# A change to a kernel

A Trainium2 kernel in Tile for eight cores. Each change is traced through the code before it is run; then its result is given, and at the end why.

## The inputs

From the reference program:

~~~python
D_MODEL = 1024
BATCH = 1
SEQ = 1024
DEPTH = 1
HEAD_DIM = 128
HEADS_PER_GROUP = 4
DILATION_GROUPS = ((128, 1), (512, 4), (2048, 16))
N_GROUPS = 3
ATT_WIDTH = HEADS_PER_GROUP * HEAD_DIM
QKV_WIDTH = N_GROUPS * ATT_WIDTH
BAND_BLOCK = 128
LRU_WIDTH = D_MODEL
LRU_BLOCKS = 16
LRU_BLOCK_DIM = LRU_WIDTH // LRU_BLOCKS
CONV_WIDTH = 4
LRU_C = 8.0
N_BRANCHES = 2
NORM_EPS = 1e-6
NEG_INF = -1e30
SPLIT_SIZES = (QKV_WIDTH, QKV_WIDTH, QKV_WIDTH, ATT_WIDTH, LRU_WIDTH, LRU_WIDTH, N_BRANCHES * D_MODEL)
IN_WIDTH = 3 * QKV_WIDTH + ATT_WIDTH + 2 * LRU_WIDTH + N_BRANCHES * D_MODEL
kernel_name = "hybrid_dilated_attn_rglru_block"
_drawn_inputs = setup_float32
def setup_float32(seed: int = 0) -> dict:
    key = jax.random.key(0)
    ks = jax.random.split(key, 20)
    f32 = jnp.float32
    nrm = lambda k, shape, s: jax.random.normal(k, shape, f32) * s
    u = jax.random.uniform(ks[13], (DEPTH, LRU_WIDTH), f32, 0.9, 0.999)
    a_base = u ** (1.0 / LRU_C)
    lru_lambda = jnp.log(a_base) - jnp.log1p(-a_base)
    return {
        "x": nrm(ks[0], (BATCH, SEQ, D_MODEL), 1.0),
        "c": nrm(ks[1], (BATCH, D_MODEL), 1.0),
        "w_mod": nrm(ks[2], (DEPTH, D_MODEL, 3 * D_MODEL), 0.5 * D_MODEL ** -0.5),
        "b_mod": nrm(ks[3], (DEPTH, 3 * D_MODEL), 0.01),
        "g_pre": 1.0 + nrm(ks[4], (DEPTH, D_MODEL), 0.05),
        "w_in": nrm(ks[5], (DEPTH, D_MODEL, IN_WIDTH), D_MODEL ** -0.5),
        "conv_w": nrm(ks[6], (DEPTH, CONV_WIDTH, LRU_WIDTH), CONV_WIDTH ** -0.5),
        "conv_b": nrm(ks[7], (DEPTH, LRU_WIDTH), 0.01),
        "w_rg": nrm(ks[8], (DEPTH, LRU_BLOCKS, LRU_BLOCK_DIM, LRU_BLOCK_DIM), LRU_BLOCK_DIM ** -0.5),
        "b_rg": nrm(ks[9], (DEPTH, LRU_WIDTH), 0.01),
        "w_ig": nrm(ks[10], (DEPTH, LRU_BLOCKS, LRU_BLOCK_DIM, LRU_BLOCK_DIM), LRU_BLOCK_DIM ** -0.5),
        "b_ig": nrm(ks[11], (DEPTH, LRU_WIDTH), 0.01),
        "lru_lambda": lru_lambda,
        "w_pa": nrm(ks[14], (DEPTH, ATT_WIDTH, D_MODEL), ATT_WIDTH ** -0.5),
        "w_pb": nrm(ks[15], (DEPTH, LRU_WIDTH, D_MODEL), LRU_WIDTH ** -0.5),
        "w_o": nrm(ks[16], (DEPTH, D_MODEL, D_MODEL), D_MODEL ** -0.5),
        "g_post": 1.0 + nrm(ks[17], (DEPTH, D_MODEL), 0.05),
    }
def setup_float32(seed=0):
    import zlib
    import numpy as np
    out = dict(_drawn_inputs(seed))
    spreads = {}
    factors = {'b_mod': 4.248,
     'g_pre': 3.398,
     'conv_b': 6.839,
     'b_rg': 64.0,
     'b_ig': 58.432,
     'g_post': 4.083}
    for name, (base, spread) in spreads.items():
        noise = np.random.default_rng([zlib.crc32(name.encode()), seed]).standard_normal(out[name].shape)
        drawn = base * np.exp(spread * noise) if base else spread * noise
        out[name] = __import__('jax').numpy.asarray(drawn.astype(out[name].dtype))
    for name, factor in factors.items():
        out[name] = (out[name] * factor).astype(out[name].dtype)
    return out
def setup_inputs():
    return {k: jnp.asarray(v).astype(jnp.bfloat16) for k, v in setup_float32(0).items()}
~~~

## The kernel

This version passes the check below.

~~~python
import concourse.bass as bass
from concourse.libnrt import PhysicalAddress, get_dma_mask_from_physical, logical_to_physical_core_id
from concourse import mybir
F32 = mybir.dt.float32
BF = mybir.dt.bfloat16
AF = mybir.ActivationFunctionType
ALU = mybir.AluOpType
AX = mybir.AxisListType
MESH = ("core_a", "core_b", "hbm")
GROUPS = [list(range(8))]
NEG = -1.0e30
EPS = 1e-6
SCALE = 128.0 ** -0.5
def input_shard_spec():
    return {
        "w_mod": (None, None, MESH),
        "b_mod": (None, MESH),
        "conv_w": (None, None, MESH),
        "conv_b": (None, MESH),
        "w_rg": (None, MESH, None, None),
        "w_ig": (None, MESH, None, None),
        "b_rg": (None, MESH),
        "b_ig": (None, MESH),
        "lru_lambda": (None, MESH),
    }
def kernel(tc, ins, outs):
    nc = tc.nc
    out = outs[0]
    x = ins["x"][0]
    w_in = ins["w_in"][0]
    w_mod = ins["w_mod"][0]
    from contextlib import ExitStack
    with ExitStack() as es:
        es.enter_context(nc.allow_low_precision(reason="bf16 activations"))
        es.enter_context(nc.allow_non_contiguous_dma(reason="weight column slices"))
        dpool = es.enter_context(tc.tile_pool(name="dpool", bufs=1, space=bass.MemoryType.DRAM))
        cst = es.enter_context(tc.sbuf_pool(name="cst", bufs=1))
        wp = es.enter_context(tc.sbuf_pool(name="wp", bufs=1))
        act = es.enter_context(tc.sbuf_pool(name="act", bufs=1))
        tmp = es.enter_context(tc.sbuf_pool(name="tmp", bufs=2))
        ps = es.enter_context(tc.psum_pool(name="ps", bufs=6))
        pacc = es.enter_context(tc.psum_pool(name="pacc", bufs=1))
        E = mybir.EngineType
        es.enter_context(tc.manual_schedule(engines={E.PE, E.Activation, E.DVE, E.Pool, E.SP}))
        def bank(name="mm"):
            return ps.tile([128, 512], F32, tag="bank", name=name)
        c_sb = cst.tile([128, 8], BF, name="c_sb")
        nc.sync.dma_start(out=c_sb[:], in_=ins["c"][0].rearrange("(p k) -> p k", k=8))
        wmod_sb = wp.tile([128, 8, 384], BF, name="wmod_sb", tag="wmod")
        nc.sync.dma_start(out=wmod_sb[:], in_=w_mod.rearrange("(p k) c -> p k c", k=8))
        bmod_sb = cst.tile([1, 384], BF, name="bmod_sb")
        gp8 = cst.tile([8, 128], BF, name="gp8")
        rank_sp = nc.sync.partition_id()
        head = rank_sp // 2
        par_sp = rank_sp % 2
        xv = x.rearrange("(t i two) d -> two t i d", i=128, two=2)
        x_sb = []
        for t in range(4):
            if t % 2 == 0:
                xp = act.tile([128, 2, 1024], BF, name=f"x_{t}", tag=f"x{t}")
            xt = xp[:, t % 2]
            nc.sync.dma_start(out=xt, in_=xv[bass.ds(par_sp, 1), t, :, :].rearrange("o i d -> (o i) d"))
            x_sb.append(xt)
            if t == 1:
                nc.sync.dma_start(out=bmod_sb[:], in_=ins["b_mod"][:, :])
                nc.sync.dma_start(out=gp8[:], in_=ins["g_pre"][0].rearrange("(k p) -> k p", p=128))
        wv = w_in.rearrange("(k p) c -> p k c", p=128)
        def load_cols(name, idx_expr, hold=False, tag=None):
            t = wp.tile([128, 8, 128], BF, name=name, tag=tag or name)
            if hold:
                nc.gpsimd.memset(t[0:1, 0, 0:1], 0.0)
            nc.sync.dma_start(out=t[:], in_=wv[:, :, bass.ds(idx_expr * 128, 128)])
            return t
        nc.scalar.preload_act_table_set("natural_log_exp_and_others")
        ident = cst.tile([128, 128], BF, name="ident")
        nc.gpsimd.memset(ident[:], 1.0)
        nc.gpsimd.affine_select(
            out=ident[:], in_=ident[:], compare_op=ALU.is_equal, fill=0.0, base=0, pattern=[[-1, 128]], channel_multiplier=1
        )
        identf = cst.tile([128, 128], F32, name="identf")
        nc.gpsimd.tensor_copy(identf[:], ident[:])
        ones_bf = cst.tile([128, 128], BF, name="ones_bf")
        nc.vector.memset(ones_bf[:], 1.0)
        zero = cst.tile([128, 384], BF, name="zero")
        nc.vector.memset(zero[:], 0.0)
        epst = cst.tile([128, 1], F32, name="epst")
        nc.vector.memset(epst[:], EPS)
        u_sb = act.tile([128, 1028], F32, name="u_sb")
        nc.vector.memset(u_sb[:, 0:4], 0.0)
        wgate = cst.tile([128, 2, 128], BF, name="wgate")
        nc.vector.memset(wgate[:], 0.0)
        gp24 = cst.tile([24, 128], BF, name="gp24")
        nc.vector.memset(gp24[:], 0.0)
        modall = cst.tile([24, 128], F32, name="modall")
        hT_oth = act.tile([128, 8, 512], BF, name="hT_oth", tag="hTo")
        kv_oth = act.tile([128, 1024], BF, name="kv_oth")
        gR = act.tile([128, 8, 256], BF, name="gR")
        lruR = act.tile([128, 8, 128], BF, name="lruR")
        attR = act.tile([128, 8, 64], BF, name="attR")
        es2 = es.enter_context(ExitStack())
        cc = es2.enter_context(
            tc.collective(
                replica_groups=GROUPS, sems=8,
                shared_outs=[modall[:], hT_oth[:], kv_oth[:], gR[:], lruR[:], attR[:]],
            )
        )
        se = cst.tile([128, 3, 8], F32, name="se")
        nc.scalar.activation(out=se[:, 0], in_=c_sb[:], func=AF.Exp, scale=-1.0)
        nc.vector.tensor_scalar(out=se[:, 1], in0=se[:, 0], scalar1=1e30, scalar2=1.0, op0=ALU.min, op1=ALU.add)
        nc.vector.reciprocal(out=se[:, 2], in_=se[:, 1])
        sc_bf = cst.tile([128, 8], BF, name="sc_bf")
        nc.vector.tensor_mul(out=sc_bf[:], in0=se[:, 2], in1=c_sb[:])
        warm = bank("warm")
        for i_ in range(12):
            nc.tensor.matmul(warm[:, 0:384], lhsT=ones_bf[:], rhs=zero[:], start=True, stop=True)
        pmod = bank("pmod")
        for k in range(8):
            nc.tensor.matmul(pmod[0:1, 0:384], lhsT=sc_bf[:, k : k + 1], rhs=wmod_sb[:, k], start=(k == 0), stop=(k == 7))
        for i_ in range(5):
            nc.tensor.matmul(warm[:, 0:384], lhsT=ones_bf[:], rhs=zero[:], start=True, stop=True)
        modrow = cst.tile([1, 384], F32, name="modrow")
        nc.vector.tensor_add(out=modrow[:], in0=pmod[0:1, 0:384], in1=bmod_sb[:])
        inc = cc.remote_dma_broadcast_einops(
            modall[:], modrow[:], remote_sem=cc.sems[0], repeat="R o (w f) -> S (R o w) f", sizes={"w": 3}
        )
        cc.wait_inc(cc.sems[0], inc, acquire=[modall[:]])
        w_q, w_k, w_v = {}, {}, {}
        w_k[0] = load_cols("wk0", head + 12, hold=True)
        w_v[0] = load_cols("wv0", head + 24)
        w_q[0] = load_cols("wq0", head)
        w_u = load_cols("wu", rank_sp + 40)
        lrows = cst.tile([8, 128], BF, name="lrows")
        nc.sync.dma_start(out=lrows[0:4, :], in_=ins["conv_w"][0])
        for i_, nm in enumerate(("conv_b", "b_rg", "b_ig", "lru_lambda")):
            nc.sync.dma_start(out=lrows[4 + i_ : 5 + i_, :], in_=ins[nm][:, :])
        ss = tmp.tile([128, 5], F32, name="ss")
        sqp = [(0, 0, 1024), (2, 0, 1024), (3, 0, 512), (1, 0, 1024), (3, 512, 1024)]
        for i_, (t, lo, hi) in enumerate(sqp):
            junk = tmp.tile([128, 1024], BF, name="junk", tag="junk" if i_ < 3 else "junkd", bufs=2 if i_ < 3 else 1)
            if i_ < 3:
                nc.scalar.activation(
                    out=junk[:, 0 : hi - lo], in_=x_sb[t][:, lo:hi], func=AF.Square, accum_out=ss[:, (0, 2, 3)[i_] : (1, 3, 4)[i_]]
                )
            else:
                nc.vector.scalar_tensor_tensor(
                    out=junk[:, 0 : hi - lo], in0=x_sb[t][:, lo:hi], scalar=1.0, in1=x_sb[t][:, lo:hi], op0=ALU.mult,
                    op1=ALU.mult, accum_out=ss[:, (1 if i_ == 3 else 4) : (2 if i_ == 3 else 5)],
                )
        nc.vector.tensor_add(out=ss[:, 3:4], in0=ss[:, 3:4], in1=ss[:, 4:5])
        ls = tmp.tile([128, 4], F32, name="ls")
        nc.scalar.activation(out=ls[:], in_=ss[:, 0:4], func=AF.Ln, scale=1.0 / 1024, bias=epst[:])
        rs = tmp.tile([128, 4], F32, name="rs")
        nc.scalar.activation(out=rs[:], in_=ls[:], func=AF.Exp, scale=-0.5)
        pcol = bank("pcol")
        nc.tensor.matmul(pcol[:, 0:8], lhsT=gp8[:], rhs=ident[0:8, 0:8], start=True, stop=True)
        pmt = bank("pmt")
        nc.tensor.matmul(pmt[:, 0:24], lhsT=modall[:], rhs=identf[0:24, 0:24], start=True, stop=True)
        pmv = pmt[:, 0:24].rearrange("p (w r) -> p w r", w=3)
        for i_ in range(9):
            nc.tensor.matmul(warm[:, 0:384], lhsT=ones_bf[:], rhs=zero[:], start=True, stop=True)
        gcol = cst.tile([128, 8], F32, name="gcol")
        nc.vector.tensor_copy(gcol[:], pcol[:, 0:8])
        shift = cst.tile([128, 8], F32, name="shift")
        gs = cst.tile([128, 8], F32, name="gs")
        nc.vector.tensor_copy(shift[:], pmv[:, 0])
        nc.vector.scalar_tensor_tensor(out=gs[:], in0=pmv[:, 1], scalar=1.0, in1=gcol[:], op0=ALU.add, op1=ALU.mult)
        hT_own = act.tile([128, 8, 512], BF, name="hT_own", tag="hTw")
        diags = []
        for t in range(4):
            dg = tmp.tile([128, 128], BF, name="dg", bufs=4)
            nc.vector.tensor_scalar(out=dg[:], in0=ident[:], scalar1=rs[:, t : t + 1], scalar2=None, op0=ALU.mult)
            diags.append(dg)
        for k in range(8):
            pt = bank("pt")
            for t in range(4):
                nc.tensor.matmul(
                    pt[:, 128 * t : 128 * t + 128], lhsT=x_sb[t][:, 128 * k : 128 * k + 128], rhs=diags[t][:],
                    start=True, stop=True,
                )
            dst = hT_own[:, k]
            if k % 2 == 0:
                nc.scalar.activation(out=dst, in_=pt[:], func=AF.Identity, scale=gs[:, k : k + 1], bias=shift[:, k : k + 1])
            else:
                nc.vector.tensor_scalar(
                    out=dst, in0=pt[:], scalar1=gs[:, k : k + 1], scalar2=shift[:, k : k + 1], op0=ALU.mult, op1=ALU.add
                )
        hTs = (hT_own, hT_oth)
        def proj(w, half, name):
            p = bank(name)
            for k in range(8):
                nc.tensor.matmul(p[:], lhsT=w[:, k], rhs=hTs[half][:, k], start=(k == 0), stop=(k == 7))
            return p
        def vproj(g, name):
            p = bank(name)
            for b in range(4):
                for k in range(8):
                    hk = hT_own[:, k]
                    l = hk[:, 128 * b : 128 * b + 128] if g == 0 else gorder(hk, 1)[:, b // 2, b % 2]
                    nc.tensor.matmul(p[:, 128 * b : 128 * b + 128], lhsT=l, rhs=w_v[g][:, k], start=(k == 0), stop=(k == 7))
            return p
        def gorder(ap, g):
            if g == 1:
                return ap.rearrange("p (b i s) -> p s b i", b=2, s=2)
            if g == 2:
                return ap.rearrange("p (l m e) -> p m e l", m=4, e=2)
            return ap
        def gshape(ap, g):
            if g == 1:
                return ap.rearrange("p (s b i) -> p s b i", b=2, s=2)
            if g == 2:
                return ap.rearrange("p (m e l) -> p m e l", m=4, e=2)
            return ap
        kv_own = act.tile([128, 1024], BF, name="kv_own")
        p = proj(w_k[0], 0, "pk0")
        nc.vector.tensor_copy(kv_own[:, 0:512], p[:])
        p = vproj(0, "pv0")
        nc.scalar.activation(out=kv_own[:, 512:1024], in_=p[:], func=AF.Copy)
        for arm in tc.SwitchCoreId([mybir.EngineType.Pool], n=128):
            dst = PhysicalAddress.from_phys(logical_to_physical_core_id(arm.logical ^ 1, arm.node_id_4), node_id=arm.node_id_4)
            to = dict(pid=dst.pnc, routing_id=dst.rid, dma_engine_mask=get_dma_mask_from_physical(arm.pa.phys, dst.phys))
            for i_ in range(2):
                cc.remote_dma(hT_oth[:, 4 * i_ : 4 * i_ + 4], hT_own[:, 4 * i_ : 4 * i_ + 4], remote_sem=cc.sems[1], **to)
        cc.wait_inc(cc.sems[1], 32, acquire=[hT_oth[:]])
        w_q[1] = load_cols("wq1", head + 4, hold=True)
        w_k[1] = load_cols("wk1", head + 16)
        w_q[2] = load_cols("wq2", head + 8)
        w_k[2] = load_cols("wk2", head + 20)
        for n_, nm in enumerate(("w_rg", "w_ig")):
            for b_ in range(2):
                nc.sync.dma_start(
                    out=wgate[64 * b_ : 64 * b_ + 64, n_, 64 * b_ : 64 * b_ + 64], in_=ins[nm][0, b_]
                )
        for arm in tc.SwitchCoreId([mybir.EngineType.Pool], n=128):
            dst = PhysicalAddress.from_phys(logical_to_physical_core_id(arm.logical ^ 1, arm.node_id_4), node_id=arm.node_id_4)
            to = dict(pid=dst.pnc, routing_id=dst.rid, dma_engine_mask=get_dma_mask_from_physical(arm.pa.phys, dst.phys))
            cc.remote_dma(kv_oth[:], kv_own[:], remote_sem=cc.sems[2], **to)
        cc.wait_inc(cc.sems[2], 16, acquire=[kv_oth[:]])
        w_v[1] = load_cols("wv1", head + 28, hold=True)
        w_v[2] = load_cols("wv2", head + 32)
        w_g = load_cols("wg", rank_sp + 48)
        w_ga = load_cols("wga", head + 36)
        w_m = wp.tile([128, 8, 256], BF, name="wm")
        nc.sync.dma_start(out=w_m[:], in_=wv[:, :, bass.ds(rank_sp * 256 + 7168, 256)])
        wpb_sb = wp.tile([128, 8, 1024], BF, name="wpb_sb")
        nc.sync.dma_start(out=wpb_sb[:], in_=ins["w_pb"][0].rearrange("(k p) c -> p k c", p=128))
        wpa_sb = wp.tile([128, 4, 1024], BF, name="wpa_sb")
        nc.sync.dma_start(out=wpa_sb[:], in_=ins["w_pa"][0].rearrange("(k p) c -> p k c", p=128))
        nc.sync.dma_start(out=gp24[16:24, :], in_=ins["g_post"][0].rearrange("(k p) -> k p", p=128))
        wo_sb = wp.tile([128, 8, 1024], BF, name="wo_sb")
        nc.sync.dma_start(out=wo_sb[:], in_=ins["w_o"][0].rearrange("(k p) c -> p k c", p=128))
        xo_sb = cst.tile([128, 1024], BF, name="xo_sb")
        xov = x.rearrange("(s j two) d -> s two j d", j=64, two=2)
        for e in range(2):
            nc.sync.dma_start(
                out=xo_sb[64 * e : 64 * e + 64, :],
                in_=xov[bass.ds(rank_sp, 1), e, :, :].rearrange("o j d -> (o j) d"),
            )
        rank = nc.partition_id()
        par = rank % 2
        oth = 1 - par
        def sel(t, base, step, cm, n=128, src=None):
            nc.gpsimd.affine_select(
                out=t, in_=t if src is None else src, compare_op=ALU.is_ge, fill=NEG, base=base,
                pattern=step if isinstance(step, list) else [[step, n]], channel_multiplier=cm,
            )
        mB = cst.tile([128, 5, 128], BF, name="mB")
        sel(mB[:, 0], 0, 1, -1, src=zero[:, :128])
        sel(mB[:, 0], 64, -1, 1)
        sel(mB[:, 1], -64, -1, 1, src=zero[:, :128])
        sel(mB[:, 2], 0, 1, -1, src=zero[:, :128])
        sel(mB[:, 3], 0, -1, 1, src=zero[:, :128])
        sel(mB[:, 4], 0, 1, -1, src=zero[:, :128])
        sel(mB[:, 4, 64:128], -64, [[0, 64]], 1)
        mBo2 = cst.tile([128, 2, 2, 128], BF, name="mBo2")
        for v in range(2):
            sel(mBo2[:, v, 0], -(1 - v), 1, -1, src=zero[:, :128])
            sel(mBo2[:, v, 0], 64 - v, -1, 1)
            sel(mBo2[:, v, 1], -(64 + v), -1, 1, src=zero[:, :128])
        mBo = cst.tile([128, 2, 128], BF, name="mBo")
        nc.gpsimd.tensor_copy(mBo[:].unsqueeze(1), mBo2[:, bass.ds(par, 1)])
        mA0 = cst.tile([128, 2, 192], BF, name="mA0")
        mAo2 = cst.tile([128, 2, 192], BF, name="mAo2")
        sel(mA0[:, 0], 0, 1, -1, 192, src=zero[:, :192])
        sel(mA0[:, 0], 64, -1, 1, 192)
        for v in range(2):
            sel(mAo2[:, v], -v, 1, -1, 192, src=zero[:, :192])
            sel(mAo2[:, v], 63 + v, -1, 1, 192)
        nc.gpsimd.tensor_copy(mA0[:, 1:2], mAo2[:, bass.ds(par, 1)])
        mA0f = cst.tile([128, 2, 128], BF, name="mA0f")
        nc.gpsimd.tensor_copy(mA0f[:], mA0[:, :, 64:192])
        mA1 = cst.tile([128, 384], BF, name="mA1")
        sel(mA1[:, 0:128], 0, -1, 1, src=zero[:, :128])
        sel(mA1[:, 128:256], 0, 1, -1, src=zero[:, :128])
        sel(mA1[:, 256:384], 0, -1, 1, src=zero[:, :128])
        mA2 = cst.tile([128, 128], BF, name="mA2")
        sel(mA2[:], 0, -1, 1, src=zero[:, :128])
        sel(mA2[:, 0:64], 63, [[0, 64]], -1)
        qT, kT = {}, {}
        qT[0] = act.tile([128, 512], BF, name="qT0")
        p = proj(w_q[0], 0, "pq0")
        nc.scalar.activation(out=qT[0][:], in_=p[:], func=AF.Copy)
        plc = bank("plc")
        nc.tensor.matmul(plc[:, 0:8], lhsT=lrows[:], rhs=ident[0:8, 0:8], start=True, stop=True)
        lcol = cst.tile([128, 8], F32, name="lcol")
        nc.vector.tensor_copy(lcol[:], plc[:, 0:8])
        hb = cst.tile([128, 2], F32, name="hb")
        nc.vector.tensor_scalar(out=hb[:], in0=lcol[:, 5:7], scalar1=0.5, scalar2=None, op0=ALU.mult)
        spt = cst.tile([128, 6], F32, name="spt")
        lam = lcol[:, 7:8]
        nc.vector.tensor_scalar(out=spt[:, 0:1], in0=lam, scalar1=-1.0, scalar2=0.0, op0=ALU.mult, op1=ALU.max)
        nc.scalar.activation(out=spt[:, 1:2], in_=lam, func=AF.Abs)
        nc.scalar.activation(out=spt[:, 2:3], in_=spt[:, 1:2], func=AF.Exp, scale=-1.0)
        nc.scalar.activation(out=spt[:, 3:4], in_=spt[:, 2:3], func=AF.Ln, bias=1.0)
        nc.vector.tensor_add(out=spt[:, 4:5], in0=spt[:, 0:1], in1=spt[:, 3:4])
        zc = cst.tile([128, 4], F32, name="zc")
        for i_, m_ in enumerate((4.0, -4.0, -8.0)):
            nc.vector.tensor_scalar(out=zc[:, i_ : i_ + 1], in0=spt[:, 4:5], scalar1=m_, scalar2=None, op0=ALU.mult)
        nc.scalar.preload_act_table_set("exp_and_others")
        uview = u_sb[:, 4:1028].rearrange("p (j two) -> p two j", two=2)
        for half in range(2):
            p = proj(w_u, half, "pu")
            nc.scalar.activation(
                out=uview[:, bass.ds(par if half == 0 else oth, 1), :], in_=p[:].unsqueeze(1), func=AF.Copy
            )
        uc = act.tile([128, 1024], F32, name="uc")
        nc.vector.tensor_scalar(
            out=uc[:], in0=u_sb[:, 4:1028], scalar1=lcol[:, 0:1], scalar2=lcol[:, 4:5], op0=ALU.mult, op1=ALU.add
        )
        for j in range(1, 4):
            nc.vector.scalar_tensor_tensor(
                out=uc[:], in0=u_sb[:, 4 - j : 1028 - j], scalar=lcol[:, j : j + 1], in1=uc[:], op0=ALU.mult, op1=ALU.add
            )
        uc_bf = act.tile([128, 1024], BF, name="uc_bf")
        nc.gpsimd.tensor_copy(uc_bf[:], uc[:])
        kT[0] = (kv_own[:, 0:512], kv_oth[:, 0:512])
        mt = act.tile([128, 12], F32, name="mt")
        def masked_max(col, scores, mask, w):
            jk = tmp.tile([128, 384], F32, name="jk")
            nc.vector.tensor_tensor_reduce(
                out=jk[:, 0:w], in0=scores, in1=mask, scale=-1.0, scalar=3.0e38, op0=ALU.add, op1=ALU.min,
                accum_out=mt[:, col : col + 1],
            )
        for g in (1, 2):
            qT[g] = act.tile([128, 512], BF, name=f"qT{g}")
            p = proj(w_q[g], 0, f"pq{g}")
            nc.scalar.activation(out=gshape(qT[g][:], g), in_=gorder(p[:], g), func=AF.Copy)
            kT[g] = act.tile([128, 512], BF, name=f"kT{g}")
            p = proj(w_k[g], 0, f"pk{g}")
            nc.scalar.activation(out=gshape(kT[g][:], g), in_=gorder(p[:], g), func=AF.Copy)
            if g == 1:
                for b in range(4):
                    pa = bank("pa0")
                    w = 192 if b else 128
                    for e in range(2):
                        lo = 128 * b + 128 - w
                        nc.tensor.matmul(
                            pa[:, e * w : e * w + w], lhsT=qT[0][:, 128 * b : 128 * b + 128], rhs=kT[0][e][:, lo : lo + w],
                            start=True, stop=True,
                        )
                    if b:
                        masked_max(b, pa[:, 0:384], mA0[:].rearrange("p e c -> p (e c)"), 384)
                    else:
                        masked_max(0, pa[:, 0:256], mA0f[:].rearrange("p e c -> p (e c)"), 256)
        tr = act.tile([128, 1024], F32, name="tr", tag="tr")
        ti = act.tile([128, 1024], F32, name="ti")
        for n_, t_ in enumerate((tr, ti)):
            for hh in range(2):
                p = bank("pri")
                nc.tensor.matmul(p[:], lhsT=wgate[:, n_], rhs=uc_bf[:, 512 * hh : 512 * hh + 512], start=True, stop=True)
                nc.scalar.activation(
                    out=t_[:, 512 * hh : 512 * hh + 512], in_=p[:], func=AF.Tanh, scale=0.5, bias=hb[:, n_ : n_ + 1]
                )
        av = act.tile([128, 1024], F32, name="av", tag="x0")
        a2 = act.tile([128, 1024], F32, name="a2", tag="x2")
        nc.scalar.activation(out=av[:], in_=tr[:], func=AF.Exp, scale=zc[:, 1:2], bias=zc[:, 1:2])
        nc.scalar.activation(out=a2[:], in_=tr[:], func=AF.Exp, scale=zc[:, 2:3], bias=zc[:, 2:3])
        nc.scalar.activation(out=tr[:], in_=tr[:], func=AF.Tanh, scale=zc[:, 0:1], bias=zc[:, 0:1])
        for s in range(2):
            pa = bank("pa1")
            o = 256 * s
            nc.tensor.matmul(pa[:, 0:128], lhsT=qT[1][:, o : o + 128], rhs=kT[1][:, o : o + 128], start=True, stop=True)
            nc.tensor.matmul(pa[:, 128:384], lhsT=qT[1][:, o + 128 : o + 256], rhs=kT[1][:, o : o + 256], start=True, stop=True)
            masked_max(4 + 2 * s, pa[:, 0:128], mA1[:, 0:128], 128)
            masked_max(5 + 2 * s, pa[:, 128:384], mA1[:, 128:384], 256)
        pa = bank("pa2")
        for m in range(4):
            sl = slice(128 * m, 128 * m + 128)
            nc.tensor.matmul(pa[:, sl], lhsT=qT[2][:, sl], rhs=kT[2][:, sl], start=True, stop=True)
        for m in range(4):
            masked_max(8 + m, pa[:, 128 * m : 128 * m + 128], mA2[:], 128)
        mtb = act.tile([128, 12], BF, name="mtb")
        nc.vector.tensor_copy(mtb[:], mt[:])
        nc.vector.scalar_tensor_tensor(out=ti[:], in0=ti[:], scalar=1.0, in1=uc[:], op0=ALU.add, op1=ALU.mult)
        v_1 = act.tile([128, 4, 128], BF, name="v_1")
        p = vproj(1, "pv1")
        nc.scalar.activation(out=v_1[:].rearrange("p b c -> p (b c)"), in_=p[:], func=AF.Copy)
        pm = [bank("pm") for _ in range(3)]
        for g in range(3):
            for b in range(4):
                i_ = 4 * g + b
                if g == 0:
                    o = pm[0][:, 128 * b : 128 * b + 128]
                elif g == 1:
                    o = gorder(pm[1][:], 1)[:, b // 2, b % 2]
                else:
                    o = gorder(pm[2][:], 2)[:, b]
                nc.tensor.matmul(
                    o, lhsT=mtb[:, i_ : i_ + 1].broadcast_to([128, 128]),
                    rhs=ident[:] if g < 2 else ident[:].rearrange("p (e l) -> p e l", e=2), start=True, stop=True,
                )
        n1 = tmp.tile([128, 512], F32, name="n1", tag="t512", bufs=3)
        n0 = tmp.tile([128, 512], F32, name="n0", tag="t512", bufs=3)
        nc.vector.tensor_copy(n0[:], pm[0][:])
        nc.vector.tensor_tensor(out=n1[:], in0=pm[1][:], in1=n0[:], op=ALU.min)
        negM = act.tile([128, 512], BF, name="negM")
        nc.vector.tensor_tensor(out=negM[:], in0=pm[2][:], in1=n1[:], op=ALU.min)
        nc.vector.scalar_tensor_tensor(out=tr[:], in0=a2[:], scalar=1.0, in1=tr[:], op0=ALU.add, op1=ALU.mult)
        v_2 = act.tile([128, 4, 128], BF, name="v_2")
        PT = wp.tile([128, 24, 128], BF, name="PT", tag="wmod")
        v_own0 = kv_own[:, 512:1024].rearrange("p (b c) -> p b c", b=4)
        v_oth0 = kv_oth[:, 512:1024].rearrange("p (b c) -> p b c", b=4)
        k0, k1, k2 = kT[0], kT[1], kT[2]
        sets = [
            (mB[:, 0], 0, [(k0[0][:, 128 * b : 128 * b + 128], b, v_own0[:, b]) for b in range(4)]),
            (mBo[:, 0], 0, [(k0[1][:, 128 * b : 128 * b + 128], b, v_oth0[:, b]) for b in range(4)]),
            (mB[:, 1], 0, [(k0[0][:, 128 * b - 128 : 128 * b], b, v_own0[:, b - 1]) for b in range(1, 4)]),
            (mBo[:, 1], 0, [(k0[1][:, 128 * b - 128 : 128 * b], b, v_oth0[:, b - 1]) for b in range(1, 4)]),
            (mB[:, 2], 1, [(k1[:, 128 * b : 128 * b + 128], b, v_1[:, b]) for b in range(4)]),
            (mB[:, 3], 1, [(k1[:, 256 * s : 256 * s + 128], 2 * s + 1, v_1[:, 2 * s]) for s in range(2)]),
            (mB[:, 4], 2, [(k2[:, 128 * b : 128 * b + 128], b, v_2[:, b]) for b in range(4)]),
        ]
        def cols_of(ap, g, bl):
            if g == 0:
                return ap[:, 128 * bl[0] : 128 * (bl[-1] + 1)]
            v = gorder(ap, g)
            if g == 1 and len(bl) == 2:
                return v[:, :, 1, :]
            return v
        pt_off, mms = [], []
        base = 0
        for mask, g, tl in sets:
            n = len(tl)
            bl = [t[1] for t in tl]
            mm = tmp.tile([128, 4, 128], BF, name="mm", bufs=7)
            nv = cols_of(negM[:], g, bl)
            if g == 0:
                nc.vector.tensor_tensor(
                    out=mm[:, 0:n], in0=mask.unsqueeze(1).broadcast_to([128, n, 128]),
                    in1=nv.rearrange("p (n q) -> p n q", q=128), op=ALU.add,
                )
            elif g == 1 and n == 4:
                nc.gpsimd.tensor_tensor(
                    out=mm[:].rearrange("p (s b) q -> p s b q", b=2),
                    in0=mask.unsqueeze(1).unsqueeze(1).broadcast_to([128, 2, 2, 128]), in1=nv, op=ALU.add,
                )
            elif g == 1:
                nc.gpsimd.tensor_tensor(
                    out=mm[:, 0:2], in0=mask.unsqueeze(1).broadcast_to([128, 2, 128]), in1=nv, op=ALU.add,
                )
            else:
                nc.gpsimd.tensor_tensor(
                    out=mm[:].rearrange("p m (e l) -> p m e l", e=2),
                    in0=mask.rearrange("p (e l) -> p e l", e=2).unsqueeze(1).broadcast_to([128, 4, 2, 64]), in1=nv, op=ALU.add,
                )
            mms.append(mm)
            pt_off.append(base)
            base += n
        p = proj(w_v[2], 0, "pv2")
        vT2 = act.tile([128, 512], BF, name="vT2")
        nc.scalar.activation(out=gshape(vT2[:], 2), in_=gorder(p[:], 2), func=AF.Copy)
        nc.scalar.activation(out=tr[:], in_=tr[:], func=AF.Sqrt, scale=0.25)
        hs = a2
        nc.vector.tensor_mul(out=ti[:], in0=ti[:], in1=tr[:])
        nc.vector.tensor_tensor_scan(out=hs[:], data0=av[:], data1=ti[:], initial=0.0, op0=ALU.mult, op1=ALU.add)
        gsl = act.tile([128, 1024], F32, name="gsl")
        gview = gsl[:].rearrange("p (j two) -> p two j", two=2)
        for half in range(2):
            p = proj(w_g, half, "pg")
            tg = tmp.tile([128, 512], F32, name="tg", tag="t512", bufs=3)
            nc.scalar.activation(out=tg[:], in_=p[:], func=AF.Tanh, scale=0.5)
            nc.vector.scalar_tensor_tensor(
                out=gview[:, bass.ds(par if half == 0 else oth, 1), :], in0=tg[:].unsqueeze(1), scalar=1.0,
                in1=p[:].unsqueeze(1), op0=ALU.add, op1=ALU.mult,
            )
        def score_set(si):
            mask, g, tl = sets[si]
            n = len(tl)
            pb = bank("pb")
            for i_, (kt, b, _) in enumerate(tl):
                nc.tensor.matmul(
                    pb[:, 128 * i_ : 128 * i_ + 128], lhsT=kt, rhs=qT[g][:, 128 * b : 128 * b + 128], start=True, stop=True,
                )
            sm = tmp.tile([128, 512], F32, name="sm", tag="t512", bufs=3)
            nc.vector.tensor_add(
                out=sm[:, 0 : 128 * n], in0=pb[:, 0 : 128 * n], in1=mms[si][:, 0:n].rearrange("p n q -> p (n q)")
            )
            nc.scalar.activation(
                out=PT[:, pt_off[si] : pt_off[si] + n].rearrange("p t q -> p (t q)"), in_=sm[:, 0 : 128 * n], func=AF.Exp,
                scale=SCALE,
            )
        p = proj(w_ga, 0, "pga")
        tga = tmp.tile([128, 512], F32, name="tga", tag="t512", bufs=3)
        nc.scalar.activation(out=tga[:], in_=p[:], func=AF.Tanh, scale=0.5)
        sga = act.tile([128, 512], F32, name="sga")
        nc.vector.scalar_tensor_tensor(out=sga[:], in0=tga[:], scalar=1.0, in1=p[:], op0=ALU.add, op1=ALU.mult)
        p2 = bank("pvt")
        for b in range(4):
            nc.tensor.matmul(
                p2[:, 128 * b : 128 * b + 128], lhsT=vT2[:, 128 * b : 128 * b + 128], rhs=ident[:], start=True, stop=True
            )
        nc.scalar.activation(out=v_2[:].rearrange("p b c -> p (b c)"), in_=p2[:], func=AF.Copy)
        lruS = act.tile([128, 8, 128], BF, name="lruS")
        for e in range(2):
            nc.vector.scalar_tensor_tensor(
                out=lruS[:, :, 64 * e : 64 * e + 64], in0=hs[:].rearrange("p (s j two) -> p two s j", s=8, two=2)[:, e],
                scalar=0.5, in1=gsl[:].rearrange("p (s j two) -> p two s j", s=8, two=2)[:, e], op0=ALU.mult, op1=ALU.mult,
            )
        inc = cc.remote_dma_broadcast_einops(lruR[:], lruS[:], remote_sem=cc.sems[3], rearrange="R p S f -> S p R f")
        cc.wait_inc(cc.sems[3], inc, acquire=[lruR[:]])
        gS = act.tile([128, 8, 2, 2, 64], BF, name="gS")
        for n_ in range(2):
            for half in range(2):
                for si in ((0, 1), (2, 3), (4, 5, 6), ())[2 * n_ + half]:
                    score_set(si)
                p = proj(w_m[:, :, 128 * n_ : 128 * n_ + 128], half, "pm_")
                nc.scalar.activation(
                    out=gS[:, :, n_, bass.ds(par if half == 0 else oth, 1), :].rearrange("p s o j -> p s (o j)"),
                    in_=p[:].rearrange("p (s j) -> p s j", s=8), func=AF.Tanh, scale=0.5,
                )
        inc = cc.remote_dma_broadcast_einops(
            gR[:], gS[:].rearrange("p s a t j -> p s (a t j)"), remote_sem=cc.sems[4], rearrange="R p S f -> S p R f"
        )
        cc.wait_inc(cc.sems[4], inc, acquire=[gR[:]])
        ps0 = tmp.tile([128, 4, 128], BF, name="ps0", bufs=1)
        nc.gpsimd.tensor_add(out=ps0[:], in0=PT[:, 0:4], in1=PT[:, 4:8])
        nc.gpsimd.tensor_add(out=ps0[:, 1:4], in0=ps0[:, 1:4], in1=PT[:, 8:11])
        nc.gpsimd.tensor_add(out=ps0[:, 1:4], in0=ps0[:, 1:4], in1=PT[:, 11:14])
        nc.scalar.preload_act_table_set("natural_log_exp_and_others")
        o_acc = pacc.tile([128, 512], F32, name="o_acc", tag="acc0")
        l_acc = pacc.tile([128, 512], F32, name="l_acc", tag="acc1")
        for si, (mask, g, tl) in enumerate(sets):
            n = len(tl)
            for i_, (_, b, vt) in enumerate(tl):
                if g == 0:
                    o = o_acc[:, 128 * b : 128 * b + 128]
                elif g == 1:
                    o = gorder(o_acc[:], 1)[:, b // 2, b % 2]
                else:
                    o = gorder(o_acc[:], 2)[:, b]
                r = PT[:, pt_off[si] + i_]
                nc.tensor.matmul(
                    o, lhsT=vt, rhs=r if g < 2 else r.rearrange("p (e l) -> p e l", e=2),
                    start=(si == 0 and i_ == 0), stop=(si == len(sets) - 1 and i_ == n - 1), skip_group_check=True,
                )
        lsets = [(ps0[:], 0, range(4))] + [
            (PT[:, pt_off[si] : pt_off[si] + len(sets[si][2])], sets[si][1], [t[1] for t in sets[si][2]]) for si in (4, 5, 6)
        ]
        for si, (rhs, g, bl) in enumerate(lsets):
            nc.tensor.matmul(
                cols_of(l_acc[:], g, bl), lhsT=ones_bf[:],
                rhs=rhs if g < 2 else rhs.rearrange("p m (e l) -> p m e l", e=2),
                start=(si == 0), stop=(si == 3), skip_group_check=True,
            )
        ln_l = tmp.tile([128, 512], F32, name="ln_l", tag="t512", bufs=3)
        nc.scalar.activation(out=ln_l[:], in_=l_acc[:], func=AF.Ln, scale=2.0)
        rl = tmp.tile([128, 512], F32, name="rl", tag="t512", bufs=3)
        nc.scalar.activation(out=rl[:], in_=ln_l[:], func=AF.Exp, scale=-1.0)
        nc.vector.tensor_mul(out=rl[:], in0=rl[:], in1=sga[:])
        attS = act.tile([128, 8, 64], BF, name="attS")
        nc.vector.tensor_mul(out=attS[:].rearrange("p s j -> p (s j)"), in0=o_acc[:], in1=rl[:])
        inc = cc.remote_dma_broadcast_einops(attR[:], attS[:], remote_sem=cc.sems[5], rearrange="R p S f -> S p R f")
        cc.wait_inc(cc.sems[5], inc, acquire=[attR[:]])
        ggr = cst.tile([24, 128], F32, name="ggr")
        nc.vector.tensor_mul(out=ggr[:], in0=modall[:], in1=gp24[:])
        ggd = dpool.tile([8, 128], F32, name="ggd")
        nc.sync.dma_start(out=ggd[:], in_=ggr[16:24, :])
        gg = act.tile([128, 1024], F32, name="gg", tag="gsl")
        nc.sync.dma_start(out=gg[:], in_=ggd[:].rearrange("k p -> (k p)").unsqueeze(0).broadcast_to([128, 1024]))
        mg = act.tile([128, 8, 128], BF, name="mg", tag="kv_own")
        gRv = gR[:].rearrange("p r (a t) -> p (r a) t", a=2)
        ybs = []
        for hh in range(2):
            pb_ = bank("pyb")
            for c4 in range(4):
                c = 4 * hh + c4
                for k in range(8):
                    nc.tensor.matmul(
                        pb_[:, 128 * c4 : 128 * c4 + 128], lhsT=wpb_sb[:, k, 128 * c : 128 * c + 128], rhs=lruR[:, k],
                        start=(k == 0), stop=(k == 7),
                    )
            yb = tmp.tile([128, 4, 128], F32, name="yb", bufs=2)
            nc.vector.scalar_tensor_tensor(
                out=yb[:], in0=gRv[:, 8 + 4 * hh : 12 + 4 * hh], scalar=1.0, in1=pb_[:].rearrange("p (c t) -> p c t", c=4),
                op0=ALU.add, op1=ALU.mult,
            )
            ybs.append(yb)
        for hh in range(2):
            pa_ = bank("pya")
            for c4 in range(4):
                c = 4 * hh + c4
                for k in range(4):
                    nc.tensor.matmul(
                        pa_[:, 128 * c4 : 128 * c4 + 128], lhsT=wpa_sb[:, k, 128 * c : 128 * c + 128],
                        rhs=attR[:, 2 * k : 2 * k + 2].rearrange("p r j -> p (r j)"), start=(k == 0), stop=(k == 3),
                    )
            for q2 in range(2):
                qs = slice(2 * q2, 2 * q2 + 2)
                ya = tmp.tile([128, 2, 128], F32, name="ya", bufs=3)
                nc.vector.scalar_tensor_tensor(
                    out=ya[:], in0=gRv[:, 4 * hh + 2 * q2 : 4 * hh + 2 * q2 + 2], scalar=1.0,
                    in1=pa_[:].rearrange("p (c t) -> p c t", c=4)[:, qs], op0=ALU.add, op1=ALU.mult,
                )
                nc.vector.tensor_add(out=mg[:, 4 * hh + 2 * q2 : 4 * hh + 2 * q2 + 2], in0=ya[:], in1=ybs[hh][:, qs])
        NQ = 4
        W = 1024 // NQ
        og = act.tile([128, 1024], F32, name="og", tag="tr")
        fs = cst.tile([128, 4], F32, name="fs")
        fb = cst.tile([128, 4], F32, name="fb")
        po = [bank("po") for _ in range(NQ)]
        for ch in range(2):
            for n_ in range(NQ):
                for c in range(4 * ch, 4 * ch + 4):
                    nc.tensor.matmul(
                        po[n_][:, 0:W], lhsT=mg[:, c], rhs=wo_sb[:, c, W * n_ : W * n_ + W], start=(c == 0), stop=(c == 7)
                    )
        for n_ in range(NQ):
            sl = slice(W * n_, W * n_ + W)
            junk2 = tmp.tile([128, W], BF, name="junk2", tag="junk", bufs=2)
            nc.scalar.activation(out=junk2[:], in_=po[n_][:, 0:W], func=AF.Square, accum_out=fs[:, n_ : n_ + 1])
            if n_ < NQ - 1:
                nc.vector.tensor_scalar(
                    out=fb[:, n_ : n_ + 1], in0=fs[:, n_ : n_ + 1], scalar1=1.0 / 1024,
                    scalar2=4.0 * EPS if n_ == 0 else fb[:, n_ - 1 : n_], op0=ALU.mult, op1=ALU.add,
                )
            nc.vector.tensor_mul(out=og[:, sl], in0=po[n_][:, 0:W], in1=gg[:, sl])
        nc.scalar.activation(out=fs[:, 0:1], in_=fs[:, 3:4], func=AF.Ln, scale=1.0 / 1024, bias=fb[:, 2:3])
        nc.scalar.activation(out=fb[:, 3:4], in_=fs[:, 0:1], func=AF.Exp, scale=-0.5)
        ysend = [act.tile([128, 512], BF, name=f"ysend{n_}") for n_ in range(2)]
        yb0 = act.tile([128, 2, 8, W], BF, name="yall0", tag="hTo")
        yb1 = act.tile([128, 2, 8, W], BF, name="yall1", tag="hTw")
        yall = [yb0[:, 0], yb0[:, 1], yb1[:, 0], yb1[:, 1]]
        for n_ in range(NQ):
            sl = slice(W * n_, W * n_ + W)
            nc.vector.scalar_tensor_tensor(
                out=ysend[n_ // 2][:, W * (n_ % 2) : W * (n_ % 2) + W], in0=og[:, sl], scalar=fb[:, 3:4], in1=xo_sb[:, sl],
                op0=ALU.mult, op1=ALU.add,
            )
        es2.close()
        with tc.collective(replica_groups=GROUPS, shared_outs=[yb0[:], yb1[:]], sems=NQ, stream="out") as cc2:
            for arm in tc.SwitchCoreId([mybir.EngineType.Pool], n=128):
                me = arm.logical % 8
                dst = PhysicalAddress.from_phys(logical_to_physical_core_id(arm.logical - me, arm.node_id_4), node_id=arm.node_id_4)
                mask = get_dma_mask_from_physical(arm.pa.phys, dst.phys)
                if me == 0:
                    cc2.wait_entry_barrier(synchronizes=[yb0[:], yb1[:]])
                for n_ in range(NQ if me else 0):
                    cc2.remote_dma(
                        yall[n_][:, me], ysend[n_ // 2][:, W * (n_ % 2) : W * (n_ % 2) + W], remote_sem=cc2.sems[n_], pid=dst.pnc, routing_id=dst.rid,
                        dma_engine_mask=mask,
                    )
            ov = out[0].rearrange("(s j two) d -> two j s d", j=64, two=2)
            with tc.If(rank == 0):
                for n_ in range(NQ):
                    if n_ % 2 == 0:
                        for e in range(2):
                            eng = nc.sync if e == 0 else nc.scalar
                            eng.dma_start(
                                out=ov[e, :, 0, 256 * n_ : 256 * n_ + 512], in_=ysend[n_ // 2][64 * e : 64 * e + 64, :]
                            )
                    cc2.wait_inc(cc2.sems[n_], 3 * 16 + 4 * 8, acquire=[yall[n_]])
                    for e in range(2):
                        eng = nc.sync if e == 0 else nc.scalar
                        eng.dma_start(out=ov[e, :, 1:8, W * n_ : W * n_ + W], in_=yall[n_][64 * e : 64 * e + 64, 1:8])
~~~

## The check

Each version is built for the chip and then run in the instruction-level simulator with its race detector on. The run must end, and the outputs must be finite and agree with the reference within bounds. A version can fail by a data race, a semaphore race, a deadlock, NaN or inf, wrong values, a read of memory that it has not written, or a refusal by the build. The simulator fills memory that was never written with NaN and refuses most reads of bytes that still belong to an earlier tile. Tile gives a tile its slot at its first write; tiles of one tag take their slots in the order in which the code first writes them, while other ready work may be reordered; a deadlock over slots is found when the kernel is built. The race detector takes semaphore waits and drains, with what follows from them, as order. Queue order serves between TensorE's matmuls and transposes, except in the row-tile case below; on another engine it does not order a compute instruction's write after an earlier compute instruction's read, whatever the distance. It also counts as data races, when nothing orders them, two engines on one PSUM bank and 32-partition quadrant, reads included; two matmuls from different row tiles of one tiling mode into one bank and quadrant; and two Pool instructions in which different Q7 cores both read or both write the same 16 partitions, the cores being counted from each operand's start partition. A wait on an engine's compute instruction covers its earlier compute instructions. Most reads of SBUF or PSUM bytes last written under another tensor's name are refused, padding included.

## Change 1, to the kernel above

~~~diff
--- before.py
+++ after.py
@@ -133,24 +133,29 @@
         nc.sync.dma_start(out=lrows[0:4, :], in_=ins["conv_w"][0])
         for i_, nm in enumerate(("conv_b", "b_rg", "b_ig", "lru_lambda")):
             nc.sync.dma_start(out=lrows[4 + i_ : 5 + i_, :], in_=ins[nm][:, :])
-        ss = tmp.tile([128, 5], F32, name="ss")
-        sqp = [(0, 0, 1024), (2, 0, 1024), (3, 0, 512), (1, 0, 1024), (3, 512, 1024)]
-        for i_, (t, lo, hi) in enumerate(sqp):
-            junk = tmp.tile([128, 1024], BF, name="junk", tag="junk" if i_ < 3 else "junkd", bufs=2 if i_ < 3 else 1)
-            if i_ < 3:
-                nc.scalar.activation(
-                    out=junk[:, 0 : hi - lo], in_=x_sb[t][:, lo:hi], func=AF.Square, accum_out=ss[:, (0, 2, 3)[i_] : (1, 3, 4)[i_]]
-                )
-            else:
-                nc.vector.scalar_tensor_tensor(
-                    out=junk[:, 0 : hi - lo], in0=x_sb[t][:, lo:hi], scalar=1.0, in1=x_sb[t][:, lo:hi], op0=ALU.mult,
-                    op1=ALU.mult, accum_out=ss[:, (1 if i_ == 3 else 4) : (2 if i_ == 3 else 5)],
-                )
-        nc.vector.tensor_add(out=ss[:, 3:4], in0=ss[:, 3:4], in1=ss[:, 4:5])
+        ss = tmp.tile([128, 4], F32, name="ss")
+        ssb = tmp.tile([128, 4], F32, name="ssb")
         ls = tmp.tile([128, 4], F32, name="ls")
-        nc.scalar.activation(out=ls[:], in_=ss[:, 0:4], func=AF.Ln, scale=1.0 / 1024, bias=epst[:])
         rs = tmp.tile([128, 4], F32, name="rs")
-        nc.scalar.activation(out=rs[:], in_=ls[:], func=AF.Exp, scale=-0.5)
+        def sumsq_act(t, lo, hi):
+            junk = tmp.tile([128, 1024], BF, name="junk", tag="junk", bufs=2)
+            nc.scalar.activation(out=junk[:, 0 : hi - lo], in_=x_sb[t][:, lo:hi], func=AF.Square, accum_out=ss[:, t : t + 1])
+        def sumsq_dve(t, lo, hi):
+            junk = tmp.tile([128, 512], BF, name="junkd", bufs=1)
+            nc.vector.scalar_tensor_tensor(
+                out=junk[:, 0 : hi - lo], in0=x_sb[t][:, lo:hi], scalar=1.0, in1=x_sb[t][:, lo:hi], op0=ALU.mult,
+                op1=ALU.mult, accum_out=ssb[:, t : t + 1],
+            )
+        def rstd(lo, hi):
+            nc.scalar.activation(out=ls[:, lo:hi], in_=ss[:, lo:hi], func=AF.Ln, scale=1.0 / 1024, bias=epst[:])
+            nc.scalar.activation(out=rs[:, lo:hi], in_=ls[:, lo:hi], func=AF.Exp, scale=-0.5)
+        sumsq_act(0, 0, 1024)
+        sumsq_dve(1, 0, 512)
+        sumsq_act(1, 512, 1024)
+        nc.vector.tensor_add(out=ss[:, 1:2], in0=ss[:, 1:2], in1=ssb[:, 1:2])
+        rstd(0, 2)
+        sumsq_dve(2, 512, 1024)
+        sumsq_act(2, 0, 512)
         pcol = bank("pcol")
         nc.tensor.matmul(pcol[:, 0:8], lhsT=gp8[:], rhs=ident[0:8, 0:8], start=True, stop=True)
         pmt = bank("pmt")
@@ -165,25 +170,36 @@
         nc.vector.tensor_copy(shift[:], pmv[:, 0])
         nc.vector.scalar_tensor_tensor(out=gs[:], in0=pmv[:, 1], scalar=1.0, in1=gcol[:], op0=ALU.add, op1=ALU.mult)
         hT_own = act.tile([128, 8, 512], BF, name="hT_own", tag="hTw")
-        diags = []
-        for t in range(4):
-            dg = tmp.tile([128, 128], BF, name="dg", bufs=4)
-            nc.vector.tensor_scalar(out=dg[:], in0=ident[:], scalar1=rs[:, t : t + 1], scalar2=None, op0=ALU.mult)
-            diags.append(dg)
-        for k in range(8):
-            pt = bank("pt")
-            for t in range(4):
-                nc.tensor.matmul(
-                    pt[:, 128 * t : 128 * t + 128], lhsT=x_sb[t][:, 128 * k : 128 * k + 128], rhs=diags[t][:],
-                    start=True, stop=True,
-                )
-            dst = hT_own[:, k]
-            if k % 2 == 0:
-                nc.scalar.activation(out=dst, in_=pt[:], func=AF.Identity, scale=gs[:, k : k + 1], bias=shift[:, k : k + 1])
-            else:
-                nc.vector.tensor_scalar(
-                    out=dst, in0=pt[:], scalar1=gs[:, k : k + 1], scalar2=shift[:, k : k + 1], op0=ALU.mult, op1=ALU.add
-                )
+        diags = [tmp.tile([128, 128], BF, name="dg", bufs=4) for _ in range(4)]
+        def diag(t, eng):
+            eng.tensor_scalar(out=diags[t][:], in0=ident[:], scalar1=rs[:, t : t + 1], scalar2=None, op0=ALU.mult)
+        def transposes(th):
+            for k in range(8):
+                pt = bank("pt")
+                for t in range(2):
+                    nc.tensor.matmul(
+                        pt[:, 128 * t : 128 * t + 128], lhsT=x_sb[2 * th + t][:, 128 * k : 128 * k + 128],
+                        rhs=diags[2 * th + t][:], start=True, stop=True,
+                    )
+                dst = hT_own[:, k, 256 * th : 256 * th + 256]
+                if k % 2 == 0:
+                    nc.scalar.activation(
+                        out=dst, in_=pt[:, 0:256], func=AF.Identity, scale=gs[:, k : k + 1], bias=shift[:, k : k + 1]
+                    )
+                else:
+                    nc.vector.tensor_scalar(
+                        out=dst, in0=pt[:, 0:256], scalar1=gs[:, k : k + 1], scalar2=shift[:, k : k + 1], op0=ALU.mult, op1=ALU.add
+                    )
+        diag(0, nc.gpsimd)
+        diag(1, nc.gpsimd)
+        sumsq_dve(3, 512, 1024)
+        sumsq_act(3, 0, 512)
+        nc.vector.tensor_add(out=ss[:, 2:4], in0=ss[:, 2:4], in1=ssb[:, 2:4])
+        rstd(2, 4)
+        transposes(0)
+        diag(2, nc.vector)
+        diag(3, nc.gpsimd)
+        transposes(1)
         hTs = (hT_own, hT_oth)
         def proj(w, half, name):
             p = bank(name)
@@ -211,7 +227,13 @@
                 return ap.rearrange("p (m e l) -> p m e l", m=4, e=2)
             return ap
         kv_own = act.tile([128, 1024], BF, name="kv_own")
-        p = proj(w_k[0], 0, "pk0")
+        p = bank("pk0")
+        for th in range(2):
+            for k in range(8):
+                nc.tensor.matmul(
+                    p[:, 256 * th : 256 * th + 256], lhsT=w_k[0][:, k], rhs=hT_own[:, k, 256 * th : 256 * th + 256],
+                    start=(k == 0), stop=(k == 7),
+                )
         nc.vector.tensor_copy(kv_own[:, 0:512], p[:])
         p = vproj(0, "pv0")
         nc.scalar.activation(out=kv_own[:, 512:1024], in_=p[:], func=AF.Copy)
@@ -219,7 +241,7 @@
             dst = PhysicalAddress.from_phys(logical_to_physical_core_id(arm.logical ^ 1, arm.node_id_4), node_id=arm.node_id_4)
             to = dict(pid=dst.pnc, routing_id=dst.rid, dma_engine_mask=get_dma_mask_from_physical(arm.pa.phys, dst.phys))
             for i_ in range(2):
-                cc.remote_dma(hT_oth[:, 4 * i_ : 4 * i_ + 4], hT_own[:, 4 * i_ : 4 * i_ + 4], remote_sem=cc.sems[1], **to)
+                cc.remote_dma(hT_oth[:, :, 256 * i_ : 256 * i_ + 256], hT_own[:, :, 256 * i_ : 256 * i_ + 256], remote_sem=cc.sems[1], **to)
         cc.wait_inc(cc.sems[1], 32, acquire=[hT_oth[:]])
         w_q[1] = load_cols("wq1", head + 4, hold=True)
         w_k[1] = load_cols("wk1", head + 16)
@@ -522,6 +544,11 @@
             for half in range(2):
                 for si in ((0, 1), (2, 3), (4, 5, 6), ())[2 * n_ + half]:
                     score_set(si)
+                if n_ == 1 and half == 1:
+                    ps0 = tmp.tile([128, 4, 128], BF, name="ps0", bufs=1)
+                    nc.gpsimd.tensor_add(out=ps0[:], in0=PT[:, 0:4], in1=PT[:, 4:8])
+                    nc.gpsimd.tensor_add(out=ps0[:, 1:4], in0=ps0[:, 1:4], in1=PT[:, 8:11])
+                    nc.gpsimd.tensor_add(out=ps0[:, 1:4], in0=ps0[:, 1:4], in1=PT[:, 11:14])
                 p = proj(w_m[:, :, 128 * n_ : 128 * n_ + 128], half, "pm_")
                 nc.scalar.activation(
                     out=gS[:, :, n_, bass.ds(par if half == 0 else oth, 1), :].rearrange("p s o j -> p s (o j)"),
@@ -531,10 +558,6 @@
             gR[:], gS[:].rearrange("p s a t j -> p s (a t j)"), remote_sem=cc.sems[4], rearrange="R p S f -> S p R f"
         )
         cc.wait_inc(cc.sems[4], inc, acquire=[gR[:]])
-        ps0 = tmp.tile([128, 4, 128], BF, name="ps0", bufs=1)
-        nc.gpsimd.tensor_add(out=ps0[:], in0=PT[:, 0:4], in1=PT[:, 4:8])
-        nc.gpsimd.tensor_add(out=ps0[:, 1:4], in0=ps0[:, 1:4], in1=PT[:, 8:11])
-        nc.gpsimd.tensor_add(out=ps0[:, 1:4], in0=ps0[:, 1:4], in1=PT[:, 11:14])
         nc.scalar.preload_act_table_set("natural_log_exp_and_others")
         o_acc = pacc.tile([128, 512], F32, name="o_acc", tag="acc0")
         l_acc = pacc.tile([128, 512], F32, name="l_acc", tag="acc1")
@@ -603,23 +626,27 @@
                         pa_[:, 128 * c4 : 128 * c4 + 128], lhsT=wpa_sb[:, k, 128 * c : 128 * c + 128],
                         rhs=attR[:, 2 * k : 2 * k + 2].rearrange("p r j -> p (r j)"), start=(k == 0), stop=(k == 3),
                     )
+            yas = []
             for q2 in range(2):
-                qs = slice(2 * q2, 2 * q2 + 2)
                 ya = tmp.tile([128, 2, 128], F32, name="ya", bufs=3)
                 nc.vector.scalar_tensor_tensor(
                     out=ya[:], in0=gRv[:, 4 * hh + 2 * q2 : 4 * hh + 2 * q2 + 2], scalar=1.0,
-                    in1=pa_[:].rearrange("p (c t) -> p c t", c=4)[:, qs], op0=ALU.add, op1=ALU.mult,
-                )
-                nc.vector.tensor_add(out=mg[:, 4 * hh + 2 * q2 : 4 * hh + 2 * q2 + 2], in0=ya[:], in1=ybs[hh][:, qs])
+                    in1=pa_[:].rearrange("p (c t) -> p c t", c=4)[:, 2 * q2 : 2 * q2 + 2], op0=ALU.add, op1=ALU.mult,
+                )
+                yas.append(ya)
+            for q2 in range(2):
+                nc.vector.tensor_add(
+                    out=mg[:, 4 * hh + 2 * q2 : 4 * hh + 2 * q2 + 2], in0=yas[q2][:], in1=ybs[hh][:, 2 * q2 : 2 * q2 + 2]
+                )
         NQ = 4
         W = 1024 // NQ
         og = act.tile([128, 1024], F32, name="og", tag="tr")
         fs = cst.tile([128, 4], F32, name="fs")
         fb = cst.tile([128, 4], F32, name="fb")
         po = [bank("po") for _ in range(NQ)]
-        for ch in range(2):
+        for cs in ((0, 1), (2, 3), (4, 5, 6, 7)):
             for n_ in range(NQ):
-                for c in range(4 * ch, 4 * ch + 4):
+                for c in cs:
                     nc.tensor.matmul(
                         po[n_][:, 0:W], lhsT=mg[:, c], rhs=wo_sb[:, c, W * n_ : W * n_ + W], start=(c == 0), stop=(c == 7)
                     )
~~~

### Trace

1. Hunks in order.
 - Sum of squares: `ss` shrinks to [128,4]. `ssb` [128,4] is new. `junk` stays two slots and `junkd` becomes [128,512] BF in one slot. `ls`/`rs` are filled in column pairs.
 - Transposes: four `dg` tiles are named up front, with diags 0, 1, 3 on Pool and 2 on DVE. There are 16 `pt` tiles of 256 used columns instead of 8 of 512.
 - `pk0`: one bank, two 256-column groups.
 - Send of `hT_own`: split by token columns instead of k, on `cc.sems[1]`.
 - `ps0`: three Pool adds move before the last `w_m` projection.
 - `ya`: two multiplies come before two adds, with tag `ya` on three slots.
 - `po`: c is walked as (0,1),(2,3),(4..7).

2. Sum coverage.
 - t=0: ACT covers 0:1024 into ss[0].
 - t=1: DVE covers 0:512 into ssb[1], and ACT 512:1024 into ss[1]. The add over `1:2` joins them.
 - t=2 and t=3: DVE covers 512:1024 into ssb[2], ssb[3], and ACT 0:512 into ss[2], ss[3]. The add over `2:4` joins both after all four writes.
 - Is `ssb[:, 0:1]` read unwritten? The reads are `ssb[:, 1:2]` and `ssb[:, 2:4]` only, so no.
 - `rstd(0, 2)` and `rstd(2, 4)` cover all four columns with the same Ln/Exp formula.

3. Can ACT and DVE block each other?
 - ACT order: Square0, Square1, Ln/Exp(0:2), Square2, Square3, Ln/Exp(2:4), then even evacuations.
 - DVE order: `modrow` add, dve1, add[1], dve2, `gcol`, `shift`, `gs`, dve3, add[2:4], odd evacuations of half 0, diag 2, odd evacuations of half 1.
 - Ln(0:2) needs add[1], which needs Square1, and Square1 is earlier on ACT.
 - DVE's `shift` needs `pmt`, which needs `modall` from all cores. Each core sends `modrow`, built from `pmod` and `bmod_sb` with no sums involved.
 - add[2:4] needs Square2 and Square3, neither of which waits on DVE except through add[1].
 - There is no cycle.

4. The one-slot `junkd`: three tiles are written in turn, all by DVE, and none is read. Tile orders each new tile after the previous one's release, and that writer is already earlier on the queue. `junk` gets four ACT writes on two slots in the same manner. The largest `junkd` width is 512, which equals the new shape.

5. Are the Pool diags legal?
 - `eng.tensor_scalar(out=diags[t][:], in0=ident[:], scalar1=rs[:, t : t + 1] ...)` has every operand in SBUF. The Trainium skill bars GpSimd from PSUM, and none of these operands is there.
 - All operands start at partition 0 with 128 partitions. Each Q7 core therefore handles its own sixteen partitions, as in the neighbouring `memset(t[0:1, 0, 0:1])`, which also starts at partition 0.
 - The neighbours touch other tensors. `ident` was written on Pool by `affine_select` over the same partitions.
 - `rs` comes from ACT and is a cross-engine dependency that Tile waits on. `rs[:, 2:4]` is written in bytes disjoint from the `rs[:, 0:2]` being read.

6. Pool placement: could the diags sit behind something that needs them?
 - Earlier on Pool come the `modrow` broadcast, whatever wait belongs to `cc.sems[0]`, and the `wk0` hold memset. None of these uses `rs`.
 - After diag 3 come the `hT_own` sends, which need the diags anyway.
 - Diag 3 waits on rstd(2,4), which waits on ACT and DVE work that never reads a Pool result later than `ident`.
 - The order closes.

7. `dg` slots: four tiles, four slots, first writes in order 0, 1, 2, 3 by code. `transposes(0)` reads diags 0 and 1, and `transposes(1)` reads 2 and 3. Each is written in code before its reader, across engines that Tile synchronises.

8. `pt` loops.
 - th=0, k=0: columns 0:128 from x_sb[0], 128:256 from x_sb[1], then ACT to `hT_own[:, 0, 0:256]`.
 - th=0, k=3: DVE to `[:, 3, 0:256]`.
 - th=1, k=7: x_sb[2] and x_sb[3], then DVE to `[:, 7, 256:512]`.
 - All 8×512 columns are written and only `pt[:, 0:256]` is read.
 - Each 128-column product is a single start/stop matmul, so clearing the bank's bits by the second start changes no data.
 - Slots: 16 tiles over six banks. Each is released by its evacuation, and `gs`/`shift` are produced before the first evacuation on DVE.
 - Diag 2 on DVE follows only half-0 evacuations, whose PE writes precede the half-1 matmuls on PE. There is no ring.

9. `pk0`: th=0 runs k=0..7 into 0:256 and is complete before th=1 starts at 256:512. The Trainium skill says a first matmul clears written bits over the whole bank but not data. Group 0 needs no further accumulation, so its sum stands. Operand widths match: `w_k[0][:, k]` is 128×128 against 256 moving columns.

10. Send.
 - i_=0 moves `[:, :, 0:256]` and i_=1 moves `[:, :, 256:512]`, so source and destination agree and the union is the whole tile.
 - Two sends at the same mask still meet `wait_inc(cc.sems[1], 32)`.
 - Might the count depend on shape? The final collective waits for `3 * 16 + 4 * 8`, which suggests the count follows the route's engine mask. Mask and 128-partition leading dimension are unchanged here.
 - Runs are 256×2 = 512 B, 8 per partition, so 1024 runs per send, the same order as an eight-way broadcast of `lruS`. The last dimension is contiguous.
 - The internals of `remote_dma` are not printed. Within what is printed, nothing refuses this access pattern.

11. `ps0` move.
 - At n_=1, half=1 the set tuple is `()`. Sets 0 to 3 were issued at n_=0, writing PT rows 0:4, 4:8, 8:11 and 11:14, exactly what is read.
 - The name is bound once before `lsets`.
 - Pool now runs the adds before the `gS` send. They depend on ACT Exp and, through it, on PE and DVE work issued earlier, not on `cc.sems[4]`. A peer waiting for `gR` is only delayed.
 - The three adds update the same partitions per core, each core in its own order.

12. `ya`: at hh=0 two slots are used, at hh=1 a third and then slot 0. Slot 0's reader, the first add of hh=0, is earlier on DVE, so the release is reachable. The `mg` columns are 4hh+0..1 and 4hh+2..3, with matching `ybs[hh]` halves. No step of `pya` needs a later DVE result.

13. `po`: c takes 0,1 then 2,3 then 4..7 for each of four separate banks. start falls at c=0 and stop at c=7, one start per bank, so interleaving across banks clears no other sum. Live banks: four `po` plus two `pya`, six in all. The `pyb` banks were released by the `yb` multiplies, which are ahead on DVE.

14. Space: `junkd` falls by 1024 B per partition, and `ssb` adds two small padded slots. The total shrinks.

15. Weighing: no fault was found. The riskiest new accesses are the strided `hT_oth` send and the Pool diags. The first closes on `cc.sems[1], 32` with equal shapes and full coverage, the second on SBUF-only operands starting at partition 0. The forecast is that the version passes, with the residual doubt in the unprinted remote DMA routine.

Verdict before the run: it passes the check (chance of passing: 88 in 100).

### Result

The version was refused by the build.

~~~text
AssertionError: expected contiguous dims after the partition dim: ap=[[4096, 128], [512, 8], [1, 256]]
~~~

## Trying a fix

The assertion wants the free dims of a transfer operand to be contiguous. `hT_own` and `hT_oth` are `[128, 8, 512]`, so one partition's row is 8 x 512 = 4096 elements. The changed send takes `hT_own[:, :, 256 * i_ : 256 * i_ + 256]`: 128 partitions at step 4096, eight k rows at step 512, 256 elements at step 1. Contiguity would need the middle step to be 256, so every k row leaves a gap of 256 elements. That is exactly the printed pattern, and this line alone of the change set it off; trace step 10 accepted contiguity of the last dimension as enough. A repair has to give each send one contiguous run per partition on both sides. Splitting by k does: `[:, 4 * i_ : 4 * i_ + 4]` has step 512 over rows of 512. The other `remote_dma` calls send whole rows or single 256-column slices. Changing the layout instead would touch every projection that reads the tile.

~~~diff
--- before.py
+++ after.py
@@ -242,5 +242,5 @@
             to = dict(pid=dst.pnc, routing_id=dst.rid, dma_engine_mask=get_dma_mask_from_physical(arm.pa.phys, dst.phys))
             for i_ in range(2):
-                cc.remote_dma(hT_oth[:, :, 256 * i_ : 256 * i_ + 256], hT_own[:, :, 256 * i_ : 256 * i_ + 256], remote_sem=cc.sems[1], **to)
+                cc.remote_dma(hT_oth[:, 4 * i_ : 4 * i_ + 4], hT_own[:, 4 * i_ : 4 * i_ + 4], remote_sem=cc.sems[1], **to)
         cc.wait_inc(cc.sems[1], 32, acquire=[hT_oth[:]])
         w_q[1] = load_cols("wq1", head + 4, hold=True)
~~~

Two contiguous runs of 4 x 512 = 2048 elements cover all 4096 per partition, and two sends still meet the count of 32 on `cc.sems[1]`. Each send now depends on both transpose halves, which lie earlier on ACT, DVE and PE and need only the diags ahead on Pool, so no cycle arises. Space is unchanged. The token-halved sums, transposes and `pk0`, and the moved `ps0`, stay in. The remaining risk is a fault in those parts that the refusal hid. Chance of passing: 88 in 100.

The patched version passed the check.

The pass bears out the cause. The patch cures the fault for the check and gives up the token-wise send, so neither transfer can start before its own k rows are written by both transpose halves; the rest of the change stays. One correction: "need only the diags ahead on Pool" leaves out `identf` and the `modall` broadcast, on which `gs` rests and which are also ahead. No other send needs mending. The patched version was not run on a chip.

## Why change 1 failed

The rule comes from the message: the dims after the partition dim of an SBUF operand of `cc.remote_dma` have to merge into one run, so here each outer step has to equal the inner step times the inner count. Before the change the k-wise halves kept whole rows, which made every step meet that rule. The message does not name the call or say which operand was tested first; both have the same pattern.

On a chip. The build refuses this version, so no program exists and nothing reaches a chip.

The trace in hindsight. Step 10 visited the right line and went wrong. Its "Runs are 256×2 = 512 B, 8 per partition" already describes the gapped pattern, and it then took contiguity of the last dimension as enough.

The printed code offered a warning. In the passing kernel the other plain `cc.remote_dma` operands also give one run per partition: the whole `kv_own[:]`, `yall[n_][:, me]` and a column slice of the two-dimensional `ysend`. The change was the first to pass a gapped one. That suggested a rule without proving it.

Step 10's comparison with the `lruS` broadcast carried no weight, because that is a different routine with a `rearrange=` argument.

Step 5's comparison with the memset `t[0:1, 0, 0:1]`, as if each core handled sixteen partitions there, is loose too: that writes one partition. The diags' operands do all start at partition 0.

Step 6 says that `rstd(2, 4)` waits on work that never reads a Pool result later than `ident`. On DVE the add over `2:4` stands behind `shift`, which needs `pmt`, and `pmt` reads `identf`, copied on Pool after `ident`, and `modall`, filled by the broadcast. Both are issued before the diags, so the step's conclusion still holds, as the pass of the patched version agrees.

To carry over. When a change re-slices the SBUF operands of `cc.remote_dma`, write out the [step, count] pairs after the partition dim for both operands and check that they merge into one run; a contiguous last dim alone was refused here.
